# Two-block decoder trunk: sparse and memory attention, gated feed-forward, final norm

A Trainium2 kernel in Tile, and a series of changes to it. Each change is traced through the code, then its result is given.

The kernel runs 256 tokens of width 2048 through two attention and feed-forward blocks, keeping the residual `h` in SBUF. Most fp32 matmul operands are split into a high and a low F32R part, and `mm3` forms a product of two split operands from three TensorE matmuls into PSUM. In the feed-forward, a group with quarter weights takes its 2x2 block product over the paired slots in seven `product` steps in place of eight, and `plain` adds the remaining K tiles; 11 blocks are handled in portions of 4, 4 and 3. Transposes of finished blocks are put in `deferred` and run when a `Side` counter, advanced after each `mm3` of a `Gemm` or a `Group`, reaches their tick, so the ticks fix where they stand in program order. Tile derives all semaphores from that program order and gives tagged tiles their slots.

## The inputs

The reference program's inputs, by name, type and shape:

~~~text
x: float32 [1, 256, 2048]
mem: float32 [1, 256, 2048]
a_norm_attn: float32 [1, 2048]
a_w_in: float32 [1, 2048, 3620]
a_gate_bias: float32 [1, 36]
a_cmp_pe_k: float32 [1, 32, 128]
a_cmp_w1_k: float32 [1, 4096, 256]
a_cmp_w2_k: float32 [1, 256, 128]
a_cmp_pe_v: float32 [1, 32, 128]
a_cmp_w1_v: float32 [1, 4096, 256]
a_cmp_w2_v: float32 [1, 256, 128]
a_norm_mem: float32 [1, 2048]
a_w_mem_kv: float32 [1, 2048, 1024]
a_w_out: float32 [1, 2048, 2048]
a_norm_ffn: float32 [1, 2048]
a_w_gate: float32 [1, 2048, 5632]
a_w_up: float32 [1, 2048, 5632]
a_w_down: float32 [1, 5632, 2048]
kv_norm: float32 [2048]
w_kv_shared: float32 [2048, 1024]
b_norm_attn: float32 [1, 2048]
b_w_in: float32 [1, 2048, 2048]
b_norm_mem: float32 [1, 2048]
b_w_mem_kv: float32 [1, 2048, 1024]
b_w_out: float32 [1, 1024, 2048]
b_norm_ffn: float32 [1, 2048]
b_w_gate: float32 [1, 2048, 5632]
b_w_up: float32 [1, 2048, 5632]
b_w_down: float32 [1, 5632, 2048]
final_norm: float32 [2048]
~~~

## The kernel

This version passes the check below. Parts that the changes do not touch are left out, as marked.

~~~python
from contextlib import ExitStack
import concourse.bass as bass
import concourse.tile as tile
from concourse import mybir
from concourse._compat import with_exitstack
from concourse.masks import make_identity
F32 = mybir.dt.float32
F32R = mybir.dt.float32r
BF16 = mybir.dt.bfloat16
AF = mybir.ActivationFunctionType
ALU = mybir.AluOpType
AX = mybir.AxisListType
PSUM = bass.MemoryType.PSUM
P = 128
T = 256
D = 2048
KT = D // P
HD = 128
H_A = 12
NCMP = 15
DFF = 5632
NFB = DFF // 512
PORTIONS = ((0, 4), (4, 8), (8, 11))
NPR = 3
NSL = 8
NRK = KT - 2 * NPR
SW = NPR * NSL * P
XW = SW + NRK * T
QW = NPR * 512
WARM = 9
EPS = 1e-6
TINY = 1e-30
CLAMP = 1e25
QSCALE = HD ** -0.5
CK = 2
@with_exitstack
def decoder_trunk(ctx: ExitStack, tc: tile.TileContext, a: dict, out: bass.AP):
    nc = tc.nc
    const = ctx.enter_context(tc.tile_pool(name="const", bufs=1))
    wp = ctx.enter_context(tc.tile_pool(name="wp", bufs=4))
    dram = ctx.enter_context(tc.tile_pool(name="dram", bufs=1, space=bass.MemoryType.DRAM))
    xp = ctx.enter_context(tc.tile_pool(name="xp", bufs=1))
    small = ctx.enter_context(tc.tile_pool(name="small", bufs=6))
    work = ctx.enter_context(tc.tile_pool(name="work", bufs=1))
    work.tile([P, 20], F32, name="padw")
    phase = ctx.enter_context(ExitStack())
    aux_stack = ExitStack()
    fbufs = [1]
    fpool = mm_ps = aux_ps = mm_tags = None
    def open_phase(name, mms, auxs):
        nonlocal mm_ps, mm_tags, aux_ps
        mm_ps = phase.enter_context(tc.tile_pool(name="m" + name, bufs=1, space=PSUM))
        mm_tags = mms
        phase.enter_context(aux_stack)
        aux_ps = aux_stack.enter_context(tc.tile_pool(name="x" + name, bufs=auxs, space=PSUM))
    def mm_tile(i=0):
        tag, bufs = mm_tags[i]
        return mm_ps.tile([P, 512], F32, tag=tag, name="mm", bufs=bufs)
    ATT = (("mm", 4), ("mm", 4))
    FFN = (("b1", 2), ("b2", 2), ("b3", 2), ("b4", 1))
    def aux_tile():
        return aux_ps.tile([P, 512], F32, tag="aux", name="aux")
    def split(hi, lo, src, gain=None):
        if gain is None:
            nc.scalar.activation(hi, src, AF.Copy)
            nc.vector.tensor_sub(lo, src, hi.bitcast(F32))
        else:
            nc.scalar.activation(hi, src, AF.Copy, scale=gain)
            nc.vector.scalar_tensor_tensor(lo, src, gain, hi.bitcast(F32),
                                           op0=ALU.mult, op1=ALU.subtract)
    def mm3(o, l, r, start, stop, more=False):
        nc.tensor.matmul(o, l[0], r[0], start=start, stop=False, skip_group_check=more)
        nc.tensor.matmul(o, l[1], r[0], start=False, stop=False, skip_group_check=more)
        nc.tensor.matmul(o, l[0], r[1], start=False, stop=stop, skip_group_check=more)
    def pair(f):
        return f(0), f(1)
    def load_w(src, ncols, gain=None, after=None):
        ck = src.shape[1] // ncols
        raw = wp.tile([P, 1024], F32, tag="raw", name="raw")
        rv = raw[:, :ck * ncols]
        if after is None:
            nc.sync.dma_start(rv, src)
        else:
            for q in range(ck):
                nc.sync.dma_start(rv[:, q * ncols:(q + 1) * ncols], src[:, q * ncols:(q + 1) * ncols])
                after(q)
        rv = rv.rearrange("p (c n) -> p c n", n=ncols)
        hl = []
        for tag in ("whi", "wlo"):
            t = wp.tile([P, 1024], F32R, tag=tag, name=tag, bufs=3)
            hl.append(t[:, :ck * ncols].rearrange("p (c n) -> p c n", n=ncols))
        if gain is None:
            split(hl[0], hl[1], rv)
        else:
            for c in range(ck):
                split(hl[0][:, c, :], hl[1][:, c, :], rv[:, c, :], gain(c))
        return [(hl[0][:, c, :], hl[1][:, c, :]) for c in range(ck)]
    deferred = []
    class Side:
        def __init__(self, steps):
            self.steps, self.now, self.done, self.rate = sorted(steps, key=lambda s: s[0]), 0, 0, 1
        def tick(self, n=1):
            self.now += n * self.rate
            while self.done < len(self.steps) and self.steps[self.done][0] <= self.now:
                self.steps[self.done][1]()
                self.done += 1
        def flush(self):
            self.tick(10 ** 6)
    class Gemm:
        def __init__(self, chunks, xs, ncols, nk, gain=None):
            self.chunks, self.xs, self.ncols, self.nk, self.gain = chunks, xs, ncols, nk, gain
            self.k = 0
            self.ps = [mm_tile(i) for i in range(2)]
        def run(self, c0, c1, side, pre=None, first=None):
            for c in range(c0, c1):
                if pre is not None:
                    pre(c)
                k0 = self.k
                gain = None if self.gain is None else (lambda i: self.gain(k0 + i))
                ws = load_w(self.chunks[c], self.ncols, gain, first if c == 0 else None)
                for tt in range(2):
                    self.part(ws, tt, k0, side)
                self.k += len(ws)
        def part(self, ws, tt, k0, side):
            for i, w in enumerate(ws):
                k = k0 + i
                x = self.xs[k](tt)
                mm3(self.ps[tt][:, :self.ncols], x, w, k == 0, k == self.nk - 1)
                side.tick()
    def cols(pr):
        return lambda tt: tuple(v[:, tt * P:(tt + 1) * P] for v in pr)
    def take(steps=()):
        got = deferred + list(steps)
        deferred.clear()
        return Side(got)
    def at(fs, *ticks):
        assert len(fs) == len(ticks)
        return list(zip(ticks, fs))
    def spread(fs, first, step):
        return [(first + i * step, f) for i, f in enumerate(fs)]
    def gemm(chunks, xs, ncols, nk, gain=None, steps=(), pre=None, first=None):
        side = take(steps)
        g = Gemm(chunks, xs, ncols, nk, gain)
        g.run(0, len(chunks), side, pre, first)
        side.flush()
        return g.ps
    def wblocks(name, nb, nchunk):
        w = a[name]
        return [[w[b, c] for c in range(nchunk)] for b in range(nb)]
    ident = const.tile([P, P], F32, name="ident")
    make_identity(nc, ident)
    halfneg = const.tile([P, 2], F32, name="halfneg")
    nc.vector.memset(halfneg, -0.5)
    gains = const.tile([P, 7, KT], F32, name="gains")
    h = const.tile([P, 2, D], F32, name="h")
    const.tile([P, 32], F32, name="padc")
    open_phase("a", ATT, 3)
    ac = phase.enter_context(tc.tile_pool(name="ac", bufs=1))
    cs = ac.tile([P, 2, 2, HD], F32, name="cs")
    mask_a = ac.tile([P, 2 * P], BF16, name="mask_a")
    mask_c = ac.tile([P, 2, NCMP], BF16, name="mask_c")
    peT = ac.tile([P, 2, 32], F32, name="peT")
    gbias = ac.tile([P, 36], F32, name="gbias")
    w2 = ac.tile([P, 2, 2, HD], F32, name="w2")
    ac.tile([P, 16], F32, name="pada")
    def load_consts():
        nc.sync.dma_start(cs, a["cs"])
        nc.sync.dma_start(mask_a, a["mask_a"])
        nc.sync.dma_start(mask_c, a["mask_c"])
        nc.sync.dma_start(peT, a["peT"])
        nc.sync.dma_start(gbias, a["gate_bias"].to_broadcast([P, 36]))
        nc.sync.dma_start(w2, a["w2"])
    def finish_rstd(ssq, n):
        v = small.tile([P, 2], F32, tag="var", name="var")
        if n > 1:
            nc.vector.tensor_reduce(v, ssq, axis=AX.X, op=ALU.add)
        else:
            nc.vector.tensor_copy(v, ssq[:, :, 0])
        nc.vector.tensor_scalar(v, v, 1.0 / D, EPS, op0=ALU.mult, op1=ALU.add)
        r = small.tile([P, 2], F32, tag="rstd", name="rstd")
        nc.gpsimd.tensor_tensor(r, v, halfneg, op=ALU.pow)
        return r
    def square_sum(ssq, src):
        junk = work.tile([P, 512], F32, tag="rope2", name="junk")
        nc.scalar.activation(junk, src, AF.Square, accum_out=ssq)
    def new_ssq():
        return small.tile([P, 2, 4], F32, tag="ssq", name="ssq")
# ... lines 188 to 197 left out
    def new_x():
        return pair(lambda i: xp.tile([P, XW], F32R, tag=("xhi", "xlo")[i], name=("xhi", "xlo")[i]))
    class Plain:
        def __init__(self, gain=None):
            x = new_x()
            self.gain = gain
            self.ts = [tuple(v[:, i * 1024:(i + 1) * 1024].rearrange("p (k t) -> p k t", t=T) for v in x) for i in range(4)]
            self.kt = [tuple(v[:, i, :] for v in t) for t in self.ts for i in range(4)]
            self.xs = [cols(pr) for pr in self.kt]
        def turn(self, nb, k2):
            to_xT(nb, k2, self.ts, self.gain)
    class Paired:
        def __init__(self, x, nk, gain=None, sums=True):
            self.gain, self.sums, self.nk = gain, sums, nk
            self.S = tuple(v[:, :SW].rearrange("p (q s t) -> p q s t", s=NSL, t=P) for v in x)
            self.R = tuple(v[:, SW:].rearrange("p (k t) -> p k t", t=T) for v in x)
            self.xs = [self.at(k) for k in range(nk)]
        def at(self, k):
            if k >= 2 * NPR:
                return cols(tuple(v[:, k - 2 * NPR, :] for v in self.R))
            return lambda tt: self.slot(k // 2, ((1, 0), (2, 3))[k % 2][tt])
        def slot(self, q, s):
            return tuple(v[:, q, s, :] for v in self.S)
        def new_f(self):
            return fpool.tile([P, 4, P], F32, tag="xf", name="xf", bufs=fbufs[0])
        def finish(self, q, f):
            split(self.S[0][:, q, :4, :], self.S[1][:, q, :4, :], f)
            if self.sums:
                s = fpool.tile([P, 4, P], F32, tag="xs", name="xs", bufs=1)
                nc.vector.tensor_sub(s[:, 0, :], f[:, 0, :], f[:, 3, :])
                nc.vector.tensor_sub(s[:, 2, :], f[:, 1, :], f[:, 0, :])
                nc.vector.tensor_sub(s[:, 1, :], s[:, 0, :], f[:, 1, :])
                nc.vector.tensor_add(s[:, 3, :], f[:, 2, :], s[:, 1, :])
                split(self.S[0][:, q, 4:, :], self.S[1][:, q, 4:, :], s)
        def turn(self, nb, k2):
            k = nb * 4 + k2 * 2
            if k >= 2 * NPR:
                to_xT(nb, k2, None, self.gain, tuple(v[:, k - 2 * NPR:k - 2 * NPR + 2, :].rearrange("p c t -> p (c t)") for v in self.R))
                return
            ps = aux_tile()
            for i, (c, tt) in enumerate(((k, 1), (k, 0), (k + 1, 0), (k + 1, 1))):
                nc.tensor.transpose(ps[:, i * P:(i + 1) * P], h[:, tt, c * P:(c + 1) * P], ident)
            f = self.new_f()
            for i in range(2):
                nc.scalar.activation(f[:, i * 2:i * 2 + 2, :], ps[:, i * T:(i + 1) * T].rearrange("p (s t) -> p s t", t=P),
                                     AF.Copy, scale=self.gain(k + i))
            self.finish(k // 2, f)
        def heads(self, j, tok):
            np_ = min(max(NPR - 2 * j, 0), 2)
            fs = []
            def step(tt):
                ps = aux_tile()
                for i in range(4):
                    nc.tensor.transpose(ps[:, i * P:(i + 1) * P], tok[tt][:, i * P:(i + 1) * P], ident)
                pv = ps.rearrange("p (c t) -> p c t", t=P)
                for q in range(np_):
                    if tt == 0:
                        fs.append(self.new_f())
                    d = fs[q][:, 1:3, :] if tt == 0 else fs[q][:, 0:4:3, :]
                    nc.scalar.activation(d, pv[:, 2 * q:2 * q + 2, :], AF.Copy)
                    if tt == 1:
                        self.finish(2 * j + q, fs[q])
                if np_ < 2:
                    r0 = 4 * j + 2 * np_ - 2 * NPR
                    n = 4 - 2 * np_
                    d = tuple(v[:, r0:r0 + n, tt * P:(tt + 1) * P] for v in self.R)
                    split(d[0], d[1], pv[:, 2 * np_:, :])
            return [lambda tt=tt: step(tt) for tt in range(2)]
    def residual_block(ps, nb, ssq, op, ticks=(3, 5)):
        for tt in range(2):
            hb = h[:, tt, nb * 512:(nb + 1) * 512]
            nc.vector.tensor_add(hb, ps[tt], hb)
            square_sum(ssq[:, tt, nb:nb + 1], hb)
        deferred.extend(at([lambda k2=k2: op.turn(nb, k2) for k2 in range(2)], *ticks))
    def to_xT(nb, k2, ts, gain, dst=None):
        srcs = [h[:, tt, (nb * 4 + k2 * 2 + i) * P:(nb * 4 + k2 * 2 + i + 1) * P]
                for i in range(2) for tt in range(2)]
        dst = dst or tuple(t[:, k2 * 2:k2 * 2 + 2, :].rearrange("p c t -> p (c t)") for t in ts[nb])
        g = None if gain is None else (lambda i: gain(nb * 4 + k2 * 2 + i))
        transposed(srcs, dst, g)
    def heads_T(tok, dst):
        def step(tt):
            ps = aux_tile()
            for i in range(4):
                nc.tensor.transpose(ps[:, i * P:(i + 1) * P], tok[tt][:, i * P:(i + 1) * P], ident)
            d = tuple(v[:, :, tt * P:(tt + 1) * P] for v in dst)
            split(d[0], d[1], ps.rearrange("p (c t) -> p c t", t=P))
        return [lambda tt=tt: step(tt) for tt in range(2)]
    def scaled_tables(r, scale, tag):
        t = ac.tile([P, 2, 2, HD], F32, name=tag)
        for tt in range(2):
            nc.vector.tensor_scalar(t[:, tt], cs[:, tt], r[:, tt:tt + 1], scale,
                                    op0=ALU.mult, op1=ALU.mult)
        return t
    def rope(dst, ps, tab, tt, nh):
        z = ps.rearrange("p (h s e) -> p h s e", s=2, e=64)
        t2 = work.tile([P, 512], F32, tag="rope2", name="rope2")
# ... lines 295 to 301 left out
    def softmax_coef(den, gate=None, clamp=False):
        n = den.shape[1]
        r = small.tile([P, 4], F32, tag="coef", name="coef")
# ... lines 305 to 313 left out
    def masked(dst, src, mask, m):
        nc.vector.tensor_tensor_reduce(out=dst, in0=src, in1=mask, scale=1.0, scalar=-3e38,
                                       op0=ALU.add, op1=ALU.max, accum_out=m)
    def exp_(dst, src, negm, den):
        nc.scalar.activation(dst, src, AF.Exp, bias=negm, accum_out=den)
    def sl(t, *idx):
        return tuple(v[idx] for v in t)
    def new_E(n, tag="E"):
        return att[0].tile([P, n], F32, tag=tag, name=tag, bufs=att[1])
    def new_PT(name):
        return pair(lambda i: att[0].tile([P, 512], F32R, tag="PT", name=name, bufs=att[2]))
    def mem_head(q, mkT, mv, hd, O):
        st = {}
        def scores():
            S = aux_tile()
# ... lines 329 to 331 left out
            negm = small.tile([P, 2], F32, tag="mnegm", name="mnegm")
            den = small.tile([P, 2], F32, tag="mden", name="mden")
            nc.vector.tensor_reduce(negm, S.rearrange("p (q k) -> p q k", q=2), axis=AX.X, op=ALU.max, negate=True)
            E = new_E(512)
# ... lines 336 to 340 left out
            st["E"] = E
        def turn():
            st["PT"] = new_PT("mPT")
            transposed([st["E"][:, qt * T + mt * P:qt * T + (mt + 1) * P] for mt in range(2) for qt in range(2)], st["PT"])
        def values():
            for mt in range(2):
                mm3(O(), sl(mv, slice(None), mt, slice(hd * P, (hd + 1) * P)),
                    sl(st["PT"], slice(None), slice(mt * T, (mt + 1) * T)), mt == 0, mt == 1)
        return scores, turn, values
    def flat(t):
        return tuple(v.rearrange("p c t -> p (c t)") for v in t)
    class Out:
        def __init__(self, oT):
            self.oT, self.ps = oT, None
        def half(self, i):
            return lambda: self.tile()[:, i * T:(i + 1) * T]
        def tile(self):
            if self.ps is None:
                self.ps = aux_tile()
            return self.ps
        def done(self):
            dst = flat(self.oT())
            split(dst[0], dst[1], self.ps)
    stack = ExitStack()
    pa = stack.enter_context(tc.tile_pool(name="pa", bufs=1))
    kv4 = [pa.tile([P, 1152], F32R, tag="kv4", name="kv4", bufs=4) for _ in range(4)]
    mkT_b = pair(lambda i: kv4[i][:, :1024].rearrange("p (c t) -> p c t", t=T))
    mv_b = pair(lambda i: kv4[2 + i][:, :1024].rearrange("p (c t) -> p c t", t=512))
    memkv = [dram.tile([P, 1024], F32, name=f"memkv{i}") for i in range(4)]
    sub = ExitStack()
    p1 = sub.enter_context(tc.tile_pool(name="p1", bufs=1))
    att = (p1, 2, 4)
    def r2(name):
        return p1.tile([P, 512], F32, tag="r2", name=name, bufs=3)
    def kc4(name):
        return p1.tile([P, 1024], F32R, tag="kc4", name=name, bufs=4)
    def o_pair():
        return pair(lambda i: pa.tile([P, 2, T], F32R, tag=("ohi", "olo")[i], name=("ohi", "olo")[i], bufs=8))
    warm = work.tile([P, 512], BF16, tag="rope2", name="warm")
# ... lines 380 to 393 left out
    def load_first(i):
        nc.sync.dma_start(first_raw[:, i, :], a["memT"][:, i, :])
        if i == 0:
            nc.sync.dma_start(gains, a["gains"])
        split(first_t[0][:, i, :], first_t[1][:, i, :], first_raw[:, i, :])
        memT.append(cols((first_t[0][:, i, :], first_t[1][:, i, :])))
# ... lines 400 to 402 left out
    def load_mem(tt, e):
        raw = r2("nat")
        nc.sync.dma_start(raw, a["mem"][tt * P:(tt + 1) * P, e * 512:(e + 1) * 512])
        square_sum(mem_ssq[:, tt, e:e + 1], raw)
    def mem_evac(ps):
        z = []
        for mt in range(2):
            zt = work.tile([P, 512], F32, tag="hb", name="zk", bufs=4)
# ... lines 411 to 413 left out
    def mem_v(ps, mv):
        for mt in range(2):
            split(mv[0][:, mt, :], mv[1][:, mt, :], ps[mt], mem_r[:, mt:mt + 1])
# ... lines 417 to 421 left out
    def mem_stats():
        nonlocal mem_r
        mem_r = finish_rstd(mem_ssq, 4)
        deferred.extend(at(heads_T(mem_evac(ps), mkT_a), 2, 4))
# ... lines 426 to 430 left out
    def load_xT(c):
        raw = r2("xT_raw").rearrange("p (k t) -> p k t", t=T)
        nc.sync.dma_start(raw, a["xT"][:, c * 2:c * 2 + 2, :])
        for i in range(2):
            k = c * 2 + i
            split(xa.kt[k][0], xa.kt[k][1], raw[:, i, :], gains[:, 0, k:k + 1])
# ... lines 437 to 440 left out
    def load_x(tt):
        nc.sync.dma_start(h[:, tt, :], a["x"][tt * P:(tt + 1) * P, :])
        for e in range(4):
            square_sum(x_ssq[:, tt, e:e + 1], h[:, tt, e * 512:(e + 1) * 512])
    def x_stats():
        nonlocal x_r
        x_r = finish_rstd(x_ssq, 4)
# ... lines 448 to 454 left out
    rq = small.tile([P, 2], F32, tag="rq", name="rq", bufs=1)
    nc.vector.tensor_scalar_mul(rq, x_r, QSCALE)
    kv4 = [pa.tile([P, 1152], F32R, tag="kv4", name=("KT", "V")[i // 2], bufs=4) for i in range(4)]
    KTt = [pair(lambda i: kv4[i][:, g * 544:(g + 1) * 544].rearrange("p (b k) -> p b k", b=2)) for g in range(2)]
    V = [pair(lambda i: kv4[2 + i][:, b * 512:(b + 1) * 512].rearrange("p (t e) -> p t e", t=2)) for b in range(2)]
    vcc = pa.tile([96, 2, HD], F32R, name="vcc")
# ... lines 461 to 463 left out
    gate = small.tile([P, 2, 36], F32, tag="gate", name="gate", bufs=1)
    zmblk = [[a["a_w_gm"][b, c] for c in range(KT // CK)] for b in range(2)]
    ps0 = gemm(zmblk[0], xs, 274, KT)
    zm = [work.tile([P, 512], F32, tag="hb", name="zm", bufs=4) for _ in range(2)]
    for tt in range(2):
        z = small.tile([P, 36], F32, tag="zg", name="zg", bufs=2)
# ... lines 470 to 478 left out
    def o_slot():
        t = o_pair()
        osx.extend(cols((t[0][:, i, :], t[1][:, i, :])) for i in range(2))
        return t
    qm = pair(lambda i: p1.tile([P, 4, T], F32R, name="qm" + "hl"[i]))
# ... lines 484 to 493 left out
    def compress(kv, toks):
        st = {}
        def windows():
# ... lines 497 to 511 left out
            st["ps"] = aux_ps.tile([P, 512], F32, tag="cmp", name="cmp", bufs=1)[:60, :256]
        def hidden(c):
            for i, w in enumerate(load_w(a["w1"][kv, c], 256)):
                l = c * 4 + i
                nc.tensor.matmul(st["ps"], st["x"][l], w[0], start=l == 0, stop=False)
                nc.tensor.matmul(st["ps"], st["x"][l], w[1], start=False, stop=l == 31)
        def evac():
            st["e"] = e = new_E(512)[:60, :256]
            nc.scalar.activation(e, st["ps"], AF.Copy)
        def turn():
            e = st["e"]
            tr = aux_tile()
            for i in range(2):
                nc.tensor.transpose(tr[:, i * 60:(i + 1) * 60], e[:, i * P:(i + 1) * P], ident[:60, :60])
            z = ac.tile([P, 2, 60], F32, tag="cz", name="cz", bufs=1)
            nc.scalar.activation(z.rearrange("p i m -> p (i m)"), tr[:, :120], AF.Copy)
            s = ac.tile([P, 2, 30], F32, tag="cs", name="csg", bufs=1)
            zs = z[:, :, 0:30]
            nc.vector.tensor_add(zs, zs, z[:, :, 30:60])
            nc.scalar.activation(s, zs, AF.Exp, scale=-1.0)
            nc.vector.tensor_scalar_add(s, s, 1.0)
            nc.vector.reciprocal(s, s)
            if kv == 0:
                nc.vector.tensor_mul(zs, zs, s)
                st["h"] = z
            else:
                hc = new_E(512)[:, :384].rearrange("p (i g m) -> p i g m", i=2, g=2)
                nc.gpsimd.memset(hc, 0.0)
                for o in (0, 32, 64):
                    nc.vector.tensor_mul(hc[:, :, :, o:o + NCMP], zs.rearrange("p i (g c) -> p i g c", g=2),
                                         s.rearrange("p i (g c) -> p i g c", g=2))
                st["h"] = hc
# ... lines 544 to 560 left out
    for tt in range(2):
        t = work.tile([P, 512], F32, tag="hb", name="kctok", bufs=4)
# ... lines 563 to 567 left out
    def kv_branch(b, steps):
        ps = gemm(kvb[1 + b], xs, 512, KT, steps=steps)
        ks = []
        for tt in range(2):
            t = work.tile([P, 512], F32, tag="hb", name="ktok", bufs=4)
            rope(t[:, :256], ps[tt][:, :256], tab_k, tt, 2)
            ks.append(t)
            split(V[b][0][:, tt, :], V[b][1][:, tt, :], ps[tt][:, 256:], x_r[:, tt:tt + 1])
        def turn():
            tr = aux_tile()
            for g in range(2):
                for tt in range(2):
                    nc.tensor.transpose(tr[:, g * T + tt * P:g * T + (tt + 1) * P], ks[tt][:, g * P:(g + 1) * P], ident)
            for g in range(2):
                for tt in range(2):
                    split(KTt[g][0][:, b, tt * 144:tt * 144 + P], KTt[g][1][:, b, tt * 144:tt * 144 + P],
                          tr[:, g * T + tt * P:g * T + (tt + 1) * P])
# ... lines 585 to 587 left out
    def nsa_pair(qT, hp, hl):
# ... lines 589 to 591 left out
        def scores(hh):
            hd = hp * 2 + hh
            q = sl(qT, slice(None), hl + hh, slice(None))
            for qt in range(2):
                ql = sl(q, slice(None), slice(qt * P, (qt + 1) * P))
                negm = small.tile([P, 3], F32, tag="negm", name="negm")
                den = small.tile([P, 3], F32, tag="den", name="den")
                Ec = small.tile([P, 1, NCMP], F32, tag="Ec", name="Ec", bufs=6)
                Ef = Ec[:, 0, :]
                n = 128 * (qt + 1)
                E = new_E(2 * n, f"E{qt}").rearrange("p (b k) -> p b k", b=2)
                if qt == 0:
                    S = aux_tile()
# ... lines 605 to 608 left out
                else:
                    Sk = []
                    for b in range(2):
                        S = aux_tile()
# ... lines 613 to 634 left out
        def turn0():
            for b in range(2):
                st[b] = new_PT("PT0")
                transposed([st["E"][i][0][:, b, 0:128] for i in range(4)], st[b])
        def values0():
            O = out_.tile()
# ... lines 641 to 645 left out
            st["c"] = att[0].tile([96, 512], F32R, tag="PTc", name="PTc", bufs=1)
# ... lines 647 to 649 left out
        def values1():
            O = out_.tile()
# ... lines 652 to 663 left out
    for j in range(3):
        ps = gemm(qb[j], xs, 512, KT)
        if p2 is None:
            sub.close()
            aux_stack.close()
            aux_ps = aux_stack.enter_context(tc.tile_pool(name="xa2", bufs=4, space=PSUM))
            p2 = sub.enter_context(tc.tile_pool(name="p2", bufs=1))
            att = (p2, 4, 8)
            ecat = [p2.tile([P, 96], F32R, name=f"ecat{i}") for i in range(8)]
# ... lines 673 to 675 left out
        for tt in range(2):
            t = work.tile([P, 512], F32, tag="hb", name="qtok", bufs=4)
            rope(t, ps[tt], tab_q, tt, 4)
            tok.append(t)
        qT = pair(lambda i: p2.tile([P, 4, T], F32R, tag="qT" + "hl"[i], name="qT" + "hl"[i], bufs=1))
        deferred.extend(at(heads_T(tok, qT), 5, 8))
        A, B = (nsa_pair(qT, 2 * j + pp, 2 * pp) for pp in range(2))
# ... lines 683 to 686 left out
    def project_out(name, nk, ready, gi):
        op = Paired(new_x(), KT, lambda k: gains[:, gi, k:k + 1])
        ssq = new_ssq()
        ob = wblocks(name, 4, nk // CK)
        n = nk // CK
        side = take()
        g = [Gemm(ob[i], osx, 512, nk) for i in range(2)]
        side.rate = max(1, 8 / (2 * ready))
        for i in range(2):
            g[i].run(0, ready, side)
        side.flush()
        for i in range(2):
            side = take()
            g[i].run(ready, n, side)
            side.flush()
            residual_block(g[i].ps, i, ssq, op)
        for nb in range(2, 4):
            ps = gemm(ob[nb], osx, 512, nk)
            residual_block(ps, nb, ssq, op, (3, 5) if nb == 2 else (4, 10))
        return op, finish_rstd(ssq, 4)
    fpool = p2
    fx, f_r = project_out("a_w_out", KT, 6, 2)
    sub.close()
    stack.close()
    phase.close()
    class Group:
        late = False
        def __init__(self, op, quarters, rest, done, rest_done=None):
            self.op, self.q, self.rest, self.done, self.rest_done = op, quarters, rest, done, rest_done
            self.bank = {}
            self.r = None
            self.k0 = 0 if quarters is None else 2 * NPR
            if quarters is None:
                for i in range(3):
                    self.new(i)
        def new(self, i):
            self.bank[i] = mm_tile(i)
            return self.bank[i]
        def load(self, i):
            t = fq.tile([P, QW], F32, tag="quart", name=("q11", "q12", "q22", "q21")[i], bufs=4)
            nc.sync.dma_start(t, self.q[i])
            return t
        def product(self, b, s, t, side, start=False):
            hl = [fq.tile([P, QW], F32R, tag=n, name=n, bufs=2) for n in ("qhi", "qlo")]
            split(hl[0], hl[1], t)
            for q in range(NPR):
                mm3(self.bank[b], self.op.slot(q, s), tuple(v[:, q * 512:(q + 1) * 512] for v in hl),
                    start and q == 0, q == NPR - 1, True)
                side.tick()
        def keep(self, b):
            t = fq.tile([P, 512], F32, tag="keep", name="keep", bufs=3)
            nc.scalar.activation(t, self.bank[b], AF.Copy)
            return t
        def steps(self, side):
            def s0():
                self.q11 = self.load(0)
                self.new(0)
                self.product(0, 1, self.q11, side, True)
                self.p1 = self.keep(0)
            def s1():
                self.q12 = self.load(1)
                nc.vector.tensor_add(self.q11, self.q11, self.q12)
                self.new(2)
                self.product(2, 4, self.q11, side, True)
                self.p5 = self.keep(2)
            def s2():
                self.q22 = self.load(2)
                nc.vector.tensor_add(self.q11, self.q11, self.q22)
                b2 = self.new(1)
                self.product(1, 5, self.q11, side, True)
                nc.vector.tensor_add(b2, b2, self.p1)
                u2 = self.keep(1)
                nc.vector.tensor_sub(self.bank[2], self.bank[2], u2)
            def s3():
                nc.vector.tensor_add(self.q12, self.q12, self.q22)
                self.product(1, 6, self.q12, side)
                self.r = fq.tile([P, 512], F32, tag="rest", name="rest", bufs=2)
                nc.vector.tensor_sub(self.r, self.p5, self.bank[1])
                if self.rest_done is not None:
                    self.rest_done(self)
            def s4():
                self.q21 = self.load(3)
                self.product(0, 2, self.q21, side)
            def s5():
                nc.vector.tensor_add(self.q21, self.q21, self.q11)
                self.product(1, 3, self.q21, side)
            def s6():
                self.product(2, 7, self.q22, side)
            return [s0, s1, s2, s3, s4, s5, s6]
        def plain(self, c, side):
            if c == 0:
                self.new(3)
            ws = load_w(self.rest[c], 512)
            last = c == len(self.rest) - 1
            k = self.k0 + c
            for b in ((3, 0, 1, 2) if last else (0, 1, 2, 3)):
                x = self.op.xs[k](b % 2)
                mm3(self.bank[b], x, ws[b // 2], c == 0 and (b == 3 or self.k0 == 0), last, True)
                side.tick()
    def spacing(n, late):
        base = {16: (3, 2, 2, 2, 2, 2, 2), 10: (2, 1, 1, 2, 1, 2, 1), 6: (1, 1, 1, 1, 0, 1, 1)}[n]
        if late:
            base = (5, 0, 1, 1, 1, 1, 1)
        return base, n - sum(base)
    def run_groups(groups):
        for i, g in enumerate(groups):
            side = take()
            n = len(g.rest)
            nxt = groups[i + 1] if i + 1 < len(groups) else None
            c = 0
            if nxt is not None and nxt.q is not None:
                base, left = spacing(n, nxt.late)
                for p, s in enumerate(nxt.steps(side)):
                    for _ in range(base[p] + (left if p == 6 else 0)):
                        g.plain(c, side)
                        c += 1
                    if c == n and g.done is not None:
                        side.flush()
                        g.done(g)
                        g.done = None
                    s()
            while c < n:
                g.plain(c, side)
                c += 1
            side.flush()
            if g.done is not None:
                g.done(g)
    def ffn(pre, op, f_r, last):
        gq, gs = a[pre + "_gu_q"], a[pre + "_gu_s"]
        groups = []
        for pi, (b0, b1) in enumerate(PORTIONS):
            final = pi == len(PORTIONS) - 1
            nk = 4 * (b1 - b0)
            hp = {}
            def hop(pi=pi, nk=nk, final=final, hp=hp):
                if "op" not in hp:
                    x = pair(lambda i: fh.tile([P, XW], F32R, tag=("hThi", "hTlo")[i], name=("hThi", "hTlo")[i]))
                    hp["op"] = Paired(x, nk, sums=not (final and pre == "b"))
                return hp["op"]
            def gate_up(g, j, hop=hop, late=b1 - b0 < 4):
                up = g.bank[3]
                if g.r is not None:
                    nc.vector.tensor_add(g.r, g.r, g.bank[3])
                    up = g.r
                hb = []
                for tt in range(2):
                    t = work.tile([P, 512], F32, tag="hb", name="hb", bufs=4)
                    nc.scalar.activation(t, g.bank[tt], AF.Silu, scale=f_r[:, tt:tt + 1])
                    nc.vector.scalar_tensor_tensor(t, (g.bank[2], up)[tt], f_r[:, tt:tt + 1], t, op0=ALU.mult, op1=ALU.mult)
                    hb.append(t)
                deferred.extend(at(hop().heads(j, hb), *((4, 10) if late and j == 1 else (6, 14))))
            for b in range(b0, b1):
                done = lambda g, j=b - b0, f=gate_up: f(g, j)
                if b == 0:
                    groups.append(Group(op, None, [a[pre + "_gu_0"][k] for k in range(KT)], done))
                else:
                    groups.append(Group(op, [gq[b - 1, i] for i in range(4)], [gs[b - 1, c] for c in range(NRK)], done))
            if final and pre == "b":
                run_groups(groups)
                last([[a["b_w_down_last"][nb, c] for c in range(nk // CK)] for nb in range(4)], hop().xs, nk)
                return
            dq, ds = a[f"{pre}_dn_q"], a[f"{pre}_dn_s{pi}"]
            for n2 in range(2):
                def rest_done(g, n2=n2):
                    hbk = h[:, 1, (n2 * 2 + 1) * 512:(n2 * 2 + 2) * 512]
                    nc.vector.tensor_add(hbk, hbk, g.r)
                def done(g, n2=n2, final=final):
                    for nb in range(2):
                        ps = [g.bank[2 * nb], g.bank[2 * nb + 1]]
                        if final:
                            last(ps, n2 * 2 + nb)
                        else:
                            for tt in (1, 0):
                                hbk = h[:, tt, (n2 * 2 + nb) * 512:(n2 * 2 + nb + 1) * 512]
                                nc.vector.tensor_add(hbk, ps[tt], hbk)
                groups.append(Lazy(n2 == 0 and b1 - b0 < 4, hop, [dq[pi, n2, i] for i in range(4)], [ds[n2, c] for c in range(nk - 2 * NPR)], done, rest_done))
        run_groups(groups)
    class Lazy(Group):
        def __init__(self, late, hop, *args):
            super().__init__(None, *args)
            self.late, self.hop = late, hop
        def steps(self, side):
            self.op = self.hop()
            return super().steps(side)
    fst = ExitStack()
    def open_ffn(name):
        nonlocal fh, fq, fpool
        fbufs[0] = 2
        open_phase(name, FFN, 1)
        fh = phase.enter_context(tc.tile_pool(name="h" + name, bufs=1))
        fpool = fq = phase.enter_context(tc.tile_pool(name="q" + name, bufs=1))
    fh = fq = None
    open_ffn("fa")
    xb = None
    ssq_b = new_ssq()
    def to_b(ps, nb):
        nonlocal xb
        if xb is None:
            xb = Plain()
        residual_block(ps, nb, ssq_b, xb, ((4, 9), (14, 19), (3, 5), (7, 9))[nb])
    ffn("a", fx, f_r, to_b)
    b_r = finish_rstd(ssq_b, 4)
    xs = xb.xs
    phase.close()
    open_phase("b", ATT, 4)
    ac = phase.enter_context(tc.tile_pool(name="acb", bufs=1))
    cs = ac.tile([P, 2, 2, HD], F32, name="cs")
    nc.gpsimd.dma_start(cs, a["cs"])
    pc = stack.enter_context(tc.tile_pool(name="pc", bufs=1))
    att = (pc, 4, 6)
    mask_b = pc.tile([P, 2, 3, T], BF16, name="mask_b")
    nc.gpsimd.dma_start(mask_b, a["mask_b"])
    mb = [pc.tile([P, 1024], F32R, name=f"mb{i}") for i in range(4)]
    for i in range(4):
        nc.gpsimd.dma_start(mb[i], memkv[i])
    mkT_b = pair(lambda i: mb[i].rearrange("p (c t) -> p c t", t=T))
    mv_b = pair(lambda i: mb[2 + i].rearrange("p (c t) -> p c t", t=512))
    tab_k = scaled_tables(b_r, 1.0, "tabk")
    tab_q = scaled_tables(b_r, QSCALE, "tabq")
    rq = small.tile([P, 2], F32, tag="rq", name="rq", bufs=1)
    nc.vector.tensor_scalar_mul(rq, b_r, QSCALE)
    ksT = pair(lambda i: pc.tile([P, 4, T], F32R, name=f"ksT{i}"))
    vs = pair(lambda i: pc.tile([P, 2, 512], F32R, name=f"vs{i}"))
# ... lines 910 to 913 left out
    for tt in range(2):
        t = work.tile([P, 512], F32, tag="hb", name="kstok", bufs=4)
# ... lines 916 to 922 left out
    def ob_slot():
        t = pair(lambda i: pc.tile([P, 2, T], F32R, tag=("obhi", "oblo")[i], name=("obhi", "oblo")[i], bufs=4))
        osx.extend(cols((t[0][:, i, :], t[1][:, i, :])) for i in range(2))
        return t
    def dil_head(qT, j):
        st = {"E": []}
        out_ = Out(ob_slot)
        def scores(qt):
            kk = 128 * (qt + 1)
            S = aux_tile()
# ... lines 933 to 938 left out
            m = small.tile([P, 3], F32, tag="negm", name="negm")
            den = small.tile([P, 3], F32, tag="den", name="den")
            E = new_E(512).rearrange("p (g k) -> p g k", g=2)[:, :, :kk]
# ... lines 942 to 954 left out
        def turn():
            E = st["E"]
            st["PT"] = PT = new_PT("dPT")
            tr = aux_tile()
            for i, s in enumerate((E[0][:, :P], E[1][:, :P], E[1][:, P:])):
                nc.tensor.transpose(tr[:, i * P:(i + 1) * P], s, ident)
            split(PT[0][:, :384], PT[1][:, :384], tr[:, :384])
        def values():
            O = out_.tile()
            PT = st["PT"]
# ... lines 965 to 971 left out
    for j in range(4):
        ps = gemm(qb[j], xs, 512, KT, gain)
        tok = []
        for tt in range(2):
            t = work.tile([P, 512], F32, tag="hb", name="qtokb", bufs=4)
            rope(t[:, :384], ps[tt][:, :384], tab_q, tt, 3)
            nc.vector.tensor_scalar_mul(t[:, 384:], ps[tt][:, 384:], rq[:, tt:tt + 1])
            tok.append(t)
        qT = pair(lambda i: pc.tile([P, 4, T], F32R, tag="qTb" + "hl"[i], name="qTb" + "hl"[i], bufs=2))
        deferred.extend(at(heads_T(tok, qT), 4, 7))
        deferred.extend(at(dil_head(qT, j), 10, 13, 15, 20, 22, 25, 28, 30))
    fpool = pc
    fx, f_r = project_out("b_w_out", 8, 3, 6)
    stack.close()
    phase.close()
    open_ffn("fb")
    def final(db, hs, n):
        gfin = xp.tile([P, D], F32, tag="xhi", name="gfin")
        nc.sync.dma_start(gfin, a["final_norm"].to_broadcast([P, D]))
        ssq = new_ssq()
        def add(tt, nb, ps):
            cols = slice(nb * 512, (nb + 1) * 512)
            hb = h[:, tt, cols]
            nc.vector.tensor_add(hb, ps[tt], hb)
            square_sum(ssq[:, tt, nb:nb + 1], hb)
            if nb < 3:
                nc.vector.tensor_mul(hb, hb, gfin[:, cols])
        for nb in range(3):
            ps = gemm(db[nb], hs, 512, n)
            for tt in range(2):
                add(tt, nb, ps)
        head = small.tile([P, 2], F32, tag="head", name="head", bufs=1)
        for tt in range(2):
            nc.vector.tensor_reduce(head[:, tt:tt + 1], ssq[:, tt, 0:3], axis=AX.X, op=ALU.add)
        nc.vector.tensor_scalar(head, head, 1.0 / D, EPS, op0=ALU.mult, op1=ALU.add)
        nch = n // CK
        g = Gemm(db[3], hs, 512, n)
        side = take()
        g.run(0, nch - 2, side)
        ws = [load_w(db[3][c], 512) for c in range(nch - 2, nch)]
        k0 = g.k
        for tt in range(2):
            for i, w in enumerate(ws):
                g.part(w, tt, k0 + i * CK, side)
            add(tt, 3, g.ps)
            v = small.tile([P, 1], F32, tag="fv", name="fv")
            nc.vector.tensor_scalar(v, ssq[:, tt, 3:4], 1.0 / D, head[:, tt:tt + 1], op0=ALU.mult, op1=ALU.add)
            r = small.tile([P, 1], F32, tag="fr", name="fr")
            nc.gpsimd.tensor_tensor(r, v, halfneg[:, :1], op=ALU.pow)
            nc.scalar.activation(h[:, tt, :1024], h[:, tt, :1024], AF.Copy, scale=r)
            nc.sync.dma_start(out[tt * P:(tt + 1) * P, :1024], h[:, tt, :1024])
            nc.vector.tensor_scalar_mul(h[:, tt, 1024:1536], h[:, tt, 1024:1536], r)
            nc.vector.scalar_tensor_tensor(h[:, tt, 1536:], h[:, tt, 1536:], r, gfin[:, 1536:], op0=ALU.mult, op1=ALU.mult)
            nc.scalar.dma_start(out[tt * P:(tt + 1) * P, 1024:], h[:, tt, 1024:])
    ffn("b", fx, f_r, final)
def _rows(np, w, order=None):
    k, n = w.shape
    w = w.reshape(k // P, P, n)
    return w if order is None else w[order]
def _blocks(np, w, ncols=512, order=None, ck=CK):
    w = _rows(np, w, order)
    kt, _, n = w.shape
    w = w.reshape(kt // ck, ck, P, n // ncols, ncols)
    return np.ascontiguousarray(w.transpose(3, 0, 2, 1, 4)).reshape(n // ncols, kt // ck, P, ck * ncols)
# ... lines 1036 to 1043 left out
def _tokT(np, x):
    return np.ascontiguousarray(x.T.reshape(KT, P, T).transpose(1, 0, 2))
# ... lines 1046 to 1105 left out
def build(nc, arrays):
# ... lines 1107 to 1109 left out
    for name, v in arrays.items():
        dt = BF16 if v.dtype.itemsize == 2 else mybir.dt.from_np(v.dtype)
        aps[name] = nc.dram_tensor(f"in_{name}_dram", v.shape, dt, kind="ExternalInput").ap()
    out = nc.dram_tensor("out_0_dram", (T, D), F32, kind="ExternalOutput").ap()
# ... lines 1114 to 1126 left out
~~~

## The check

Each version is built for the chip and then run in the instruction-level simulator with its race detector on. The run must end, and the outputs must be finite and agree with the reference within bounds. A version can fail by a data race (a PSUM bank conflict among them), a semaphore race, a deadlock, NaN or inf, wrong values, a read of memory that it has not written, or a refusal by the build. The simulator fills memory that was never written with NaN and refuses most reads of bytes that still belong to an earlier tile. Tile gives a tile its slot at its first write; tiles of one tag take their slots in the order in which the code first writes them, while other ready work may be reordered; a deadlock over slots is found when the kernel is built.

## Change 1, to the kernel above

This one passes the check and is taken as given; some later changes start from it.

~~~diff
--- before.py
+++ after.py
@@ -162,7 +162,7 @@
     peT = ac.tile([P, 2, 32], F32, name="peT")
     gbias = ac.tile([P, 36], F32, name="gbias")
     w2 = ac.tile([P, 2, 2, HD], F32, name="w2")
-    ac.tile([P, 16], F32, name="pada")
+    ac.tile([P, 72], F32, name="pada")
     def load_consts():
         nc.sync.dma_start(cs, a["cs"])
         nc.sync.dma_start(mask_a, a["mask_a"])
@@ -710,7 +710,6 @@
     stack.close()
     phase.close()
     class Group:
-        late = False
         def __init__(self, op, quarters, rest, done, rest_done=None):
             self.op, self.q, self.rest, self.done, self.rest_done = op, quarters, rest, done, rest_done
             self.bank = {}
@@ -783,10 +782,8 @@
                 x = self.op.xs[k](b % 2)
                 mm3(self.bank[b], x, ws[b // 2], c == 0 and (b == 3 or self.k0 == 0), last, True)
                 side.tick()
-    def spacing(n, late):
+    def spacing(n):
         base = {16: (3, 2, 2, 2, 2, 2, 2), 10: (2, 1, 1, 2, 1, 2, 1), 6: (1, 1, 1, 1, 0, 1, 1)}[n]
-        if late:
-            base = (5, 0, 1, 1, 1, 1, 1)
         return base, n - sum(base)
     def run_groups(groups):
         for i, g in enumerate(groups):
@@ -795,7 +792,7 @@
             nxt = groups[i + 1] if i + 1 < len(groups) else None
             c = 0
             if nxt is not None and nxt.q is not None:
-                base, left = spacing(n, nxt.late)
+                base, left = spacing(n)
                 for p, s in enumerate(nxt.steps(side)):
                     for _ in range(base[p] + (left if p == 6 else 0)):
                         g.plain(c, side)
@@ -823,7 +820,7 @@
                     x = pair(lambda i: fh.tile([P, XW], F32R, tag=("hThi", "hTlo")[i], name=("hThi", "hTlo")[i]))
                     hp["op"] = Paired(x, nk, sums=not (final and pre == "b"))
                 return hp["op"]
-            def gate_up(g, j, hop=hop, late=b1 - b0 < 4):
+            def gate_up(g, j, hop=hop):
                 up = g.bank[3]
                 if g.r is not None:
                     nc.vector.tensor_add(g.r, g.r, g.bank[3])
@@ -859,12 +856,12 @@
                             for tt in (1, 0):
                                 hbk = h[:, tt, (n2 * 2 + nb) * 512:(n2 * 2 + nb + 1) * 512]
                                 nc.vector.tensor_add(hbk, ps[tt], hbk)
-                groups.append(Lazy(n2 == 0 and b1 - b0 < 4, hop, [dq[pi, n2, i] for i in range(4)], [ds[n2, c] for c in range(nk - 2 * NPR)], done, rest_done))
+                groups.append(Lazy(hop, [dq[pi, n2, i] for i in range(4)], [ds[n2, c] for c in range(nk - 2 * NPR)], done, rest_done))
         run_groups(groups)
     class Lazy(Group):
-        def __init__(self, late, hop, *args):
+        def __init__(self, hop, *args):
             super().__init__(None, *args)
-            self.late, self.hop = late, hop
+            self.hop = hop
         def steps(self, side):
             self.op = self.hop()
             return super().steps(side)
~~~

## Change 2, on top of change 1

~~~diff
--- before.py
+++ after.py
@@ -37,18 +37,19 @@
 def decoder_trunk(ctx: ExitStack, tc: tile.TileContext, a: dict, out: bass.AP):
     nc = tc.nc
     const = ctx.enter_context(tc.tile_pool(name="const", bufs=1))
-    wp = ctx.enter_context(tc.tile_pool(name="wp", bufs=4))
     dram = ctx.enter_context(tc.tile_pool(name="dram", bufs=1, space=bass.MemoryType.DRAM))
     xp = ctx.enter_context(tc.tile_pool(name="xp", bufs=1))
     small = ctx.enter_context(tc.tile_pool(name="small", bufs=6))
     work = ctx.enter_context(tc.tile_pool(name="work", bufs=1))
-    work.tile([P, 20], F32, name="padw")
+    work.tile([P, 96], F32, name="padw")
     phase = ctx.enter_context(ExitStack())
     aux_stack = ExitStack()
     fbufs = [1]
-    fpool = mm_ps = aux_ps = mm_tags = None
-    def open_phase(name, mms, auxs):
-        nonlocal mm_ps, mm_tags, aux_ps
+    fpool = wp = wbufs = mm_ps = aux_ps = mm_tags = None
+    def open_phase(name, raws, parts, mms, auxs):
+        nonlocal wp, wbufs, mm_ps, mm_tags, aux_ps
+        wp = phase.enter_context(tc.tile_pool(name="w" + name, bufs=1))
+        wbufs = raws, parts
         mm_ps = phase.enter_context(tc.tile_pool(name="m" + name, bufs=1, space=PSUM))
         mm_tags = mms
         phase.enter_context(aux_stack)
@@ -76,7 +77,7 @@
         return f(0), f(1)
     def load_w(src, ncols, gain=None, after=None):
         ck = src.shape[1] // ncols
-        raw = wp.tile([P, 1024], F32, tag="raw", name="raw")
+        raw = wp.tile([P, 1024], F32, tag="raw", name="raw", bufs=wbufs[0])
         rv = raw[:, :ck * ncols]
         if after is None:
             nc.sync.dma_start(rv, src)
@@ -87,7 +88,7 @@
         rv = rv.rearrange("p (c n) -> p c n", n=ncols)
         hl = []
         for tag in ("whi", "wlo"):
-            t = wp.tile([P, 1024], F32R, tag=tag, name=tag, bufs=3)
+            t = wp.tile([P, 1024], F32R, tag=tag, name=tag, bufs=wbufs[1])
             hl.append(t[:, :ck * ncols].rearrange("p (c n) -> p c n", n=ncols))
         if gain is None:
             split(hl[0], hl[1], rv)
@@ -154,7 +155,7 @@
     gains = const.tile([P, 7, KT], F32, name="gains")
     h = const.tile([P, 2, D], F32, name="h")
     const.tile([P, 32], F32, name="padc")
-    open_phase("a", ATT, 3)
+    open_phase("a", 4, 3, ATT, 3)
     ac = phase.enter_context(tc.tile_pool(name="ac", bufs=1))
     cs = ac.tile([P, 2, 2, HD], F32, name="cs")
     mask_a = ac.tile([P, 2 * P], BF16, name="mask_a")
@@ -162,7 +163,7 @@
     peT = ac.tile([P, 2, 32], F32, name="peT")
     gbias = ac.tile([P, 36], F32, name="gbias")
     w2 = ac.tile([P, 2, 2, HD], F32, name="w2")
-    ac.tile([P, 72], F32, name="pada")
+    ac.tile([P, 8], F32, name="pada")
     def load_consts():
         nc.sync.dma_start(cs, a["cs"])
         nc.sync.dma_start(mask_a, a["mask_a"])
@@ -268,7 +269,7 @@
             hb = h[:, tt, nb * 512:(nb + 1) * 512]
             nc.vector.tensor_add(hb, ps[tt], hb)
             square_sum(ssq[:, tt, nb:nb + 1], hb)
-        deferred.extend(at([lambda k2=k2: op.turn(nb, k2) for k2 in range(2)], *ticks))
+        deferred.extend(at([lambda k2=k2: op.turn(nb, k2) for k2 in range(2)], 3, 5))
     def to_xT(nb, k2, ts, gain, dst=None):
         srcs = [h[:, tt, (nb * 4 + k2 * 2 + i) * P:(nb * 4 + k2 * 2 + i + 1) * P]
                 for i in range(2) for tt in range(2)]
@@ -523,9 +524,9 @@
             tr = aux_tile()
             for i in range(2):
                 nc.tensor.transpose(tr[:, i * 60:(i + 1) * 60], e[:, i * P:(i + 1) * P], ident[:60, :60])
-            z = ac.tile([P, 2, 60], F32, tag="cz", name="cz", bufs=1)
+            z = work.tile([P, 2, 60], F32, tag="cz", name="cz", bufs=1)
             nc.scalar.activation(z.rearrange("p i m -> p (i m)"), tr[:, :120], AF.Copy)
-            s = ac.tile([P, 2, 30], F32, tag="cs", name="csg", bufs=1)
+            s = work.tile([P, 2, 30], F32, tag="cs", name="csg", bufs=1)
             zs = z[:, :, 0:30]
             nc.vector.tensor_add(zs, zs, z[:, :, 30:60])
             nc.scalar.activation(s, zs, AF.Exp, scale=-1.0)
@@ -702,7 +703,7 @@
             residual_block(g[i].ps, i, ssq, op)
         for nb in range(2, 4):
             ps = gemm(ob[nb], osx, 512, nk)
-            residual_block(ps, nb, ssq, op, (3, 5) if nb == 2 else (4, 10))
+            residual_block(ps, nb, ssq, op)
         return op, finish_rstd(ssq, 4)
     fpool = p2
     fx, f_r = project_out("a_w_out", KT, 6, 2)
@@ -831,7 +832,7 @@
                     nc.scalar.activation(t, g.bank[tt], AF.Silu, scale=f_r[:, tt:tt + 1])
                     nc.vector.scalar_tensor_tensor(t, (g.bank[2], up)[tt], f_r[:, tt:tt + 1], t, op0=ALU.mult, op1=ALU.mult)
                     hb.append(t)
-                deferred.extend(at(hop().heads(j, hb), *((4, 10) if late and j == 1 else (6, 14))))
+                deferred.extend(at(hop().heads(j, hb), 5, 8))
             for b in range(b0, b1):
                 done = lambda g, j=b - b0, f=gate_up: f(g, j)
                 if b == 0:
@@ -869,7 +870,7 @@
     def open_ffn(name):
         nonlocal fh, fq, fpool
         fbufs[0] = 2
-        open_phase(name, FFN, 1)
+        open_phase(name, 4, 2, FFN, 1)
         fh = phase.enter_context(tc.tile_pool(name="h" + name, bufs=1))
         fpool = fq = phase.enter_context(tc.tile_pool(name="q" + name, bufs=1))
     fh = fq = None
@@ -880,19 +881,19 @@
         nonlocal xb
         if xb is None:
             xb = Plain()
-        residual_block(ps, nb, ssq_b, xb, ((4, 9), (14, 19), (3, 5), (7, 9))[nb])
+        residual_block(ps, nb, ssq_b, xb)
     ffn("a", fx, f_r, to_b)
     b_r = finish_rstd(ssq_b, 4)
     xs = xb.xs
     phase.close()
-    open_phase("b", ATT, 4)
+    open_phase("b", 4, 3, ATT, 4)
     ac = phase.enter_context(tc.tile_pool(name="acb", bufs=1))
     cs = ac.tile([P, 2, 2, HD], F32, name="cs")
-    nc.gpsimd.dma_start(cs, a["cs"])
+    nc.sync.dma_start(cs, a["cs"])
     pc = stack.enter_context(tc.tile_pool(name="pc", bufs=1))
     att = (pc, 4, 6)
     mask_b = pc.tile([P, 2, 3, T], BF16, name="mask_b")
-    nc.gpsimd.dma_start(mask_b, a["mask_b"])
+    nc.sync.dma_start(mask_b, a["mask_b"])
     mb = [pc.tile([P, 1024], F32R, name=f"mb{i}") for i in range(4)]
     for i in range(4):
         nc.gpsimd.dma_start(mb[i], memkv[i])
~~~

The change opens `wp` per phase with two `whi` and `wlo` buffers in the FFN phases, moves `cz` and `csg` to `work`, fixes deferred ticks and moves two loads to `nc.sync`. Two things are to be checked: whether ticks 5 and 8 place the `heads` writes before `product` in `s0` reads them, and whether two buffers hold every `whi` and `wlo` tile live at once in `final`.

In the last portion, index 2 is written by block 9's second step, through `finish`, in the side of block 10. That group runs two `plain` calls before `s0` of the first down group, and each ticks four times. Step one runs at tick 5 and step two at tick 8, inside the last `side.tick()` of the second `plain`. `s0` begins after it, so `product` reads `slot(2, 1)` behind its write in program order, and Tile makes the matmul wait. Indices 0 and 1 were flushed with block 9's side. A four-block portion has flushed both `heads` steps of `j = 1` one group earlier.

In `final`, `n` is 12 and `CK` is 2, so `nch` is 6. `g.run(0, nch - 2, side)` loads chunks 0 to 3 one at a time, and each chunk's tiles are last read by its own `part` calls. Those matmuls need nothing from chunks 4 and 5. `ws` then holds two `whi` and two `wlo` across both values of `tt`, against two slots each, and no `load_w` follows. `plain` also keeps only one pair.

Verdict: it passes the check.

Result: the version passed the check.

## Change 3, on top of change 1

~~~diff
--- before.py
+++ after.py
@@ -820,7 +820,7 @@
                     x = pair(lambda i: fh.tile([P, XW], F32R, tag=("hThi", "hTlo")[i], name=("hThi", "hTlo")[i]))
                     hp["op"] = Paired(x, nk, sums=not (final and pre == "b"))
                 return hp["op"]
-            def gate_up(g, j, hop=hop):
+            def gate_up(g, j, hop=hop, late=b1 - b0 < 4):
                 up = g.bank[3]
                 if g.r is not None:
                     nc.vector.tensor_add(g.r, g.r, g.bank[3])
@@ -831,7 +831,7 @@
                     nc.scalar.activation(t, g.bank[tt], AF.Silu, scale=f_r[:, tt:tt + 1])
                     nc.vector.scalar_tensor_tensor(t, (g.bank[2], up)[tt], f_r[:, tt:tt + 1], t, op0=ALU.mult, op1=ALU.mult)
                     hb.append(t)
-                deferred.extend(at(hop().heads(j, hb), *((4, 10) if late and j == 1 else (6, 14))))
+                deferred.extend(at(hop().heads(j, hb), 6, 14))
             for b in range(b0, b1):
                 done = lambda g, j=b - b0, f=gate_up: f(g, j)
                 if b == 0:
~~~

The change restores the `late` default argument of `gate_up` and sets the deferred `heads` steps to ticks 6 and 14 for every block. Two things are to be checked: whether `plain` reads each `R` column of `hThi` and `hTlo` only after `heads` has written it, and whether the last portion's `finish(2, ...)` is issued before `product` in `s0` reads `slot(2, 1)`.

In the last portion `r0 = 4 * j + 2 * np_ - 2 * NPR` gives `R` columns 0 and 1 for `j = 1`, and columns 2 to 5 for `j = 2`. Column c is first read by `plain(c, side)` of the first down group. Columns 0 and 1 are flushed with block 10's side. Then `plain(0)` ends at tick 4, `s0` at 7, `plain(1)` at 11 and `s1` at 14, where the second step runs before `plain(2)`. In a four-block portion columns 6 to 9 are complete at tick 14, inside `plain(2)`. That place holds.

`finish(2, ...)` belongs to block 9's second step, now at tick 14 of block 10's side. `spacing(10)` puts two `plain` calls, 8 ticks, before `s0`. `product` ticks to 9 after `slot(0, 1)`, to 10 after `slot(1, 1)`, and then reads `slot(2, 1)`, four ticks too early.

`hThi` has one buffer, so that matmul meets bytes still owned by the second portion's tile. On a chip it would take that portion's values. The restored `late` argument is read nowhere.

Verdict: it reads memory that it has not written, or goes out of bounds.

Result: the version read memory that it had not written, or went out of bounds.

~~~text
RuntimeError: Attempt to read data for sbuf tensor hThi_8701 (id: 1541) accessed memory that's potentially conflicting with
  - hThi_6791 (line 820, id: 1213)
~~~

## Change 4, on top of change 2

~~~diff
--- before.py
+++ after.py
@@ -41,7 +41,6 @@
     xp = ctx.enter_context(tc.tile_pool(name="xp", bufs=1))
     small = ctx.enter_context(tc.tile_pool(name="small", bufs=6))
     work = ctx.enter_context(tc.tile_pool(name="work", bufs=1))
-    work.tile([P, 96], F32, name="padw")
     phase = ctx.enter_context(ExitStack())
     aux_stack = ExitStack()
     fbufs = [1]
@@ -163,7 +162,7 @@
     peT = ac.tile([P, 2, 32], F32, name="peT")
     gbias = ac.tile([P, 36], F32, name="gbias")
     w2 = ac.tile([P, 2, 2, HD], F32, name="w2")
-    ac.tile([P, 8], F32, name="pada")
+    ac.tile([P, 32], F32, name="pada")
     def load_consts():
         nc.sync.dma_start(cs, a["cs"])
         nc.sync.dma_start(mask_a, a["mask_a"])
@@ -220,16 +219,16 @@
         def slot(self, q, s):
             return tuple(v[:, q, s, :] for v in self.S)
         def new_f(self):
-            return fpool.tile([P, 4, P], F32, tag="xf", name="xf", bufs=fbufs[0])
+            return fpool.tile([P, NSL, P], F32, tag="xf", name="xf", bufs=fbufs[0])
         def finish(self, q, f):
-            split(self.S[0][:, q, :4, :], self.S[1][:, q, :4, :], f)
+            n = 4
             if self.sums:
-                s = fpool.tile([P, 4, P], F32, tag="xs", name="xs", bufs=1)
-                nc.vector.tensor_sub(s[:, 0, :], f[:, 0, :], f[:, 3, :])
-                nc.vector.tensor_sub(s[:, 2, :], f[:, 1, :], f[:, 0, :])
-                nc.vector.tensor_sub(s[:, 1, :], s[:, 0, :], f[:, 1, :])
-                nc.vector.tensor_add(s[:, 3, :], f[:, 2, :], s[:, 1, :])
-                split(self.S[0][:, q, 4:, :], self.S[1][:, q, 4:, :], s)
+                n = NSL
+                nc.vector.tensor_sub(f[:, 4, :], f[:, 0, :], f[:, 3, :])
+                nc.vector.tensor_sub(f[:, 6, :], f[:, 1, :], f[:, 0, :])
+                nc.vector.tensor_sub(f[:, 5, :], f[:, 4, :], f[:, 1, :])
+                nc.vector.tensor_add(f[:, 7, :], f[:, 2, :], f[:, 5, :])
+            split(self.S[0][:, q, :n, :], self.S[1][:, q, :n, :], f[:, :n, :])
         def turn(self, nb, k2):
             k = nb * 4 + k2 * 2
             if k >= 2 * NPR:
@@ -264,7 +263,7 @@
                     d = tuple(v[:, r0:r0 + n, tt * P:(tt + 1) * P] for v in self.R)
                     split(d[0], d[1], pv[:, 2 * np_:, :])
             return [lambda tt=tt: step(tt) for tt in range(2)]
-    def residual_block(ps, nb, ssq, op, ticks=(3, 5)):
+    def residual_block(ps, nb, ssq, op):
         for tt in range(2):
             hb = h[:, tt, nb * 512:(nb + 1) * 512]
             nc.vector.tensor_add(hb, ps[tt], hb)
~~~

The change widens `xf` to `NSL` slots so that `finish` forms the sums inside `f` and splits once, drops `xs`, `padw` and the `ticks` parameter, and resizes `pada`. Two things are to be checked: whether two wider `xf` buffers fit in SBUF beside the other FFN pools, and whether slots 4 to 7 of `f` hold the sums in the order `product` expects.

Per partition, two `xf` of 2048 bytes and one `xs` of 2048 become two `xf` of 4096: 8192 in place of 6144. The version it starts from opens `wp` in the FFN phases with 4 `raw`, 2 `whi` and 2 `wlo` of 4096 bytes, 32768, where the first kernel kept 40960. `cz` and `cs`, with slots rounded up to 32 bytes, add 736 bytes to `work`, and dropping `padw` removes the first kernel's 96. Against that kernel, which builds with the same `hThi`, `hTlo`, `quart`, `qhi`, `qlo`, `keep` and `rest`, the FFN phase comes to 8192 - 2048 - 736 + 96 = 5504 bytes less. Phase `a` has one `xf`, 4096 bytes in place of the old `xf` and `xs`. In phase `b`, `pc` takes 2048 more, and the printed tiles of `wp`, `acb` and `pc` come to 144384 bytes, against 151552 for `wp`, `fh` and `fq` in the first kernel's FFN phase. It fits.

`s` was copied to slots 4 to 7 of `S` in order. Its index 0, f0 - f3, is now `f[:, 4, :]`; index 2, f1 - f0, is `f[:, 6, :]`; index 1, the first sum less f1, is `f[:, 5, :]`; index 3, f2 plus that, is `f[:, 7, :]`. `product` reads 4, 5, 6 and 7 with these meanings. `split` is elementwise, so one call over eight slots writes the same values. With `sums` false, `n` is 4 and unwritten slots stay unread.

Verdict: it passes the check.

Result: the version passed the check.
